# A change to a kernel

A Trainium2 kernel in raw Bass. Each change is traced through the code before it is run; then its result is given, and at the end why.

## The inputs

From the reference program:

~~~python
D_MODEL = 1024
BATCH = 1
SEQ = 256
DEPTH = 2
D_MIX = D_MODEL
SSD_INNER = D_MIX // 2
SSD_HEAD_DIM = 64
SSD_HEADS = SSD_INNER // SSD_HEAD_DIM
SSD_GROUPS = 2
SSD_STATE = 128
SSD_CONV = 4
SSD_CHUNK = 128
SSD_XBC = SSD_INNER + 2 * SSD_GROUPS * SSD_STATE
POOL_WIDTH = D_MIX // 4
POOL_GROUPS = 4
POOL_GROUP_DIM = POOL_WIDTH // POOL_GROUPS
ATTN_WIDTH = D_MIX - SSD_INNER - POOL_WIDTH
ATTN_HEAD_DIM = 64
ATTN_HEADS = ATTN_WIDTH // ATTN_HEAD_DIM
ROPE_DIM = ATTN_HEAD_DIM // 4
ROPE_THETA = 500000.0
MOBA_BLOCK = 256
MOBA_TOPK = 3
MOBA_QCHUNK = 64
D_FF = 2816
RMS_EPS = 1e-6
OFF_Z = 0
OFF_XBC = OFF_Z + SSD_INNER
OFF_DT = OFF_XBC + SSD_XBC
OFF_POOL = OFF_DT + SSD_HEADS
OFF_Q = OFF_POOL + POOL_WIDTH
OFF_K = OFF_Q + ATTN_WIDTH
OFF_V = OFF_K + ATTN_WIDTH
IN_COLS = OFF_V + ATTN_WIDTH
GRID_W = 64
CTX_LEN = 256
HEAD_DIM = 64
N_HEADS_A = 8
N_KV_A = 2
N_HEADS_B = 8
N_KV_B = 2
G_A = N_HEADS_A // N_KV_A
G_B = N_HEADS_B // N_KV_B
QA = N_HEADS_A * HEAD_DIM
def setup_inputs(seed=0):
    out = dict(first_inputs(seed))
    for name, value in second_inputs(seed + 1).items():
        if name != "x":
            out[name + "_2"] = value
    return out
def setup_inputs(seed=0):
    import zlib
    import numpy as np
    out = dict(_drawn_inputs(seed))
    spreads = {}
    factors = {'conv_b': 4.274,
     'ctx_2': 6.201,
     'ada_b_2': 4.182,
     'norm1_g_2': 3.318,
     'norm2_g_2': 3.616,
     'qnorm_a_2': 8.0,
     'knorm_a_2': 8.0,
     'qnorm_b_2': 8.0,
     'knorm_b_2': 8.0,
     'sink_b_2': 8.0}
    for name, (base, spread) in spreads.items():
        noise = np.random.default_rng([zlib.crc32(name.encode()), seed]).standard_normal(out[name].shape)
        drawn = base * np.exp(spread * noise) if base else spread * noise
        out[name] = jnp.asarray(drawn.astype(out[name].dtype))
    for name, factor in factors.items():
        out[name] = (out[name] * factor).astype(out[name].dtype)
    return out
~~~

## The kernel

This version passes the check below. Parts that the changes do not touch are left out, as marked.

~~~python
from contextlib import ExitStack, contextmanager
import numpy as np
import concourse.bass as bass
from concourse import mybir
F32 = mybir.dt.float32
F32R = mybir.dt.float32r
ACT = mybir.ActivationFunctionType
ALU = mybir.AluOpType
AX = mybir.AxisListType.X
P = 128
S = 256
NT = S // P
D = 1024
KD = D // P
DEPTH = 2
# ... lines 16 to 18 left out
FC = 256
FB = FC // P
N1 = F1 // FC
NX = FE // FC
NM = NE * NX
GC = 512
PIECE = 2048
EPS = 1e-6
NEG = -1e30
SSD_IN, HEADS, HP = 512, 8, 64
# ... lines 29 to 32 left out
NWIDE = NE - len(CAPS)
SLOTS = sum(CAPS)
OFFS = tuple(sum(CAPS[:i]) for i in range(len(CAPS)))
LAST = NE - 1
PLAIN = OFFS[-1]
RAWS = 4
ADA = 6 * D
AC = ADA // (2 * 8)
PER_TURN = {'act_ff1': {'a_done': 2,
# ... lines 42 to 56 left out
 'act_ffn': {'a_done': 2,
             'a_free': 2,
             'd_free': 2,
             'gu0': 2,
             'raw0': 32,
# ... lines 62 to 91 stand in the diff
             'ada_in1': 16,
             'ada_sum': 2,
# ... lines 94 to 98 left out
 'dve_ff2': {'ada_bias0': 16,
# ... lines 100 to 104 left out
             'hi': 6,
             'ht_hi': 2,
# ... lines 107 to 222 stand in the diff
        self.count = {}
# ... lines 224 to 227 left out
        for turn, label in self.loops:
# ... lines 229 to 233 left out
    def loop(self, engine, label, turns, start=0):
        before = dict(self.count)
        with engine.Fori(start, start + turns) as i:
            self.loops.append((i - start if start else i, label))
            yield i
            self.loops.pop()
        per = {k: v - before.get(k, 0) for k, v in self.count.items() if v != before.get(k, 0)}
        PER_TURN_SEEN[label] = per
        for k, v in per.items():
            self.count[k] = before.get(k, 0) + v * turns
# ... lines 244 to 265 left out
def build(nc, T, out, mods):
    ctx = ExitStack()
    with ctx:
# ... lines 269 to 276 left out
        sem = Sems()
# ... lines 278 to 280 left out
        x_hi, x_lo = sb("x_hi", [P, KD, S], F32R), sb("x_lo", [P, KD, S], F32R)
        ht_hi, ht_lo = sb("ht_hi", [P, FB, S], F32R), sb("ht_lo", [P, FB, S], F32R)
        res = sb("res", [P, NT, D])
        xn = sb("xn", [P, NT, D])
        gbc = sb("gbc", [P, D])
        gcol = sb("gcol", [P, 4, KD])
        sg = sb("sg", [P, NT, FC])
        hb = sb("hb", [P, NT, FC])
        st = sb("st", [P, 2, NT])
        ident = sb("ident", [P, P])
        epsc = sb("epsc", [P, 2])
        small = sb("small", [P, 256])
# ... lines 293 to 296 left out
        mod = sb("mod", [P, KD, S])
        cmask = sb("cmask", [P, 2 * P])
        qmask = sb("qmask", [P, 3 * P])
        rcnt = sb("rcnt", [P, 2, S])
# ... lines 301 to 318 left out
        psum = ctx.enter_context(nc.psum_tensor("psum", [P, 8, 512], F32))
        Y = psum[:, 0:4, :].rearrange("p (t h) n -> p t (h n)", t=NT)
        TB, MB = psum[:, 6, :], psum[:, 7, :]
        def f(ap):
            return ap.bitcast(F32)
# ... lines 324 to 339 left out
        arg = [area(1024, 4, 384), mod[:].rearrange("p k s -> p (k s)")[:, 0:1536].rearrange("p (h n) -> p h n", n=384)]
        cT = mod
        xdt = area(3104, NT, SSD_IN)
# ... lines 343 to 345 left out
        qkT = area(6688, 4, S)
        prob = [area(7712, 384), area(5152, 384)]
        pT = [area(8096, 384), area(5536, 384)]
# ... lines 349 to 355 left out
        dtc = small[:, 52:68].rearrange("p (t h) -> p t h", h=8)
        nacs = small[:, 68:84].rearrange("p (t h) -> p t h", h=8)
        qstat = small[:, 84:108].rearrange("p (c h t) -> p c h t", c=3, t=NT)
        rope = sb("rope", [P, NT, 16])
# ... lines 360 to 390 left out
        before, count_to = rpart(0, P), rpart(P, P)
# ... lines 392 to 425 left out
        def colsof(row):
            return row.rearrange("(k p) -> p k", p=P)
# ... lines 428 to 431 left out
        def _(sp):
# ... lines 433 to 438 left out
            def plain(w, c0, n):
                v = kview(w)
                for j in range(2):
                    dst = raw[:, j, 0:4 * n].rearrange("p (k n) -> p k n", n=n)
                    piece(j, v[:, 4 * j:4 * j + 4, bass.ds(c0, n)], dst)
            def gate_up(wg, wu, c0):
                for j, w in enumerate((wg, wu)):
                    piece(j, kview(w)[:, :, bass.ds(c0, FC)],
                          raw[:, j, :].rearrange("p (k n) -> p k n", n=FC))
# ... lines 448 to 456 stand in the diff
                        down(wd, i * FC)
                else:
                    sp.wait_ge(sem["res_ready"], seen("res_ready", ada[2] * NT))
                    sp.sem_inc(sem["sp_past_wait"], 1)
                    with seen.loop(sp, label, 4) as i:
                        for q in range(2):
                            sp.wait_ge(sem[f"ada_acc{q}"], seen(f"ada_acc{q}"))
                            sp.sem_inc(sem["sp_past_wait"], 1)
                            sp.dma_start(adaw[:, q], kview(ada[0])[:, :, bass.ds(i * 2 * AC + (ada[1] * 8 + q) * AC, AC)]
                                         ).then_inc(sem[f"ada_in{q}"], 16)
                            gate_up(wg, wu, i * 2 * FC + (2 + q) * FC)
                            down(wd, i * 2 * FC + q * FC)
# ... lines 469 to 483 stand in the diff
                    for j in range(2):
                        if c == 0:
                            sp.wait_ge(sem[f"split{j}"], seen(f"split{j}"))
                        else:
                            sp.wait_ge(sem[f"ctx_used{j}"], seen(f"ctx_used{j}"))
                        sp.sem_inc(sem["sp_past_wait"], 1)
# ... lines 490 to 492 left out
                for j in range(2):
# ... lines 494 to 507 stand in the diff
                plain(T["attn_w_out_2"][0], c * GC, GC)
            ffn("sp_ffn", T["ffn_w_gate_2"][0], T["ffn_w_up_2"][0], T["ffn_w_down_2"][0],
# ... lines 510 to 520 left out
            for n, (what, c) in enumerate(PIECES):
# ... lines 522 to 526 left out
                to, arrived = raws[n % RAWS], sem[f"m_raw{n % RAWS}"]
# ... lines 528 to 538 left out
        def _(pool):
# ... lines 540 to 544 left out
            def load(dst, src, name="consts"):
                pool.dma_start(dst, src, allow_slow_non_contiguous=True).then_inc(sem[name], 16)
            nc.gpsimd.memset(uw[0][:], 0.0).then_inc(sem["pool_zero"], 1)
            nc.gpsimd.memset(uw[1][:], 0.0).then_inc(sem["pool_zero"], 1)
            nc.gpsimd.memset(poolw[:], 0.0).then_inc(sem["pool_zero"], 1)
            nc.gpsimd.memset(gcol[:], 0.0).then_inc(sem["pool_zero"], 1)
            nc.gpsimd.memset(epsc[:, 0:1], EPS).then_inc(sem["pool_zero"], 1)
# ... lines 552 to 564 stand in the diff
                    for q in range(2):
                        pool.wait_ge(sem["ada_row"], seen("ada_bias_free"))
# ... lines 567 to 570 left out
                        pool.wait_ge(sem["ada_row"], seen("ada_row"))
# ... lines 572 to 576 left out
            def link(ins):
                ins.then_inc(sem["pool_step"], 1)
                pool.wait_ge(sem["pool_step"], seen("pool_step"))
            def gains_in():
                pool.wait_ge(sem["x_lo"], seen("x_lo", KD))
                pool.sem_inc(sem["pool_past_wait"], 1)
            def columns(cols):
                gains_in()
                for n, (i, src) in enumerate(cols):
                    pool.dma_start(gcol[:, i, 0:src.shape[1]], src, allow_slow_non_contiguous=True).then_inc(sem["gain"], 16)
            def row(src):
                pool.wait_ge(sem["res_ready"], seen("res_ready", NT))
                pool.sem_inc(sem["pool_past_wait"], 1)
                pool.dma_start(gbc[:], bc(src)).then_inc(sem["gain_row"], 16)
            def pool_branch(l):
                W = T["pool_w"][l]
                pool.wait_ge(sem["uq_out"], seen("uq_out"))
# ... lines 594 to 596 left out
                src, dst = a, b
                link(nc.gpsimd.tensor_copy(um[:], a[:, :, PAD:n]))
                for g in range(4):
# ... lines 600 to 606 left out
                    src, dst = dst, src
                nc.gpsimd.tensor_tensor(um[:], pm[:], um[:], ALU.subtract).then_inc(sem["pooled"], 1)
            def mixer_loads(l):
                for dst, src in [(convw, T["conv_w"][l].rearrange("j (c p) -> p j c", p=P)),
                                 (convb, T["conv_b"][l].rearrange("(c p) -> p c", p=P)),
                                 (dskip, bc(T["d_skip"][l])), (dtb, T["dt_bias"][l].unsqueeze(1)),
                                 (alog, T["a_log"][l].unsqueeze(1))] + [
# ... lines 614 to 621 stand in the diff
                columns([(0, colsof(T["mix_norm_pre"][l]))])
                row(T["mix_norm_post"][l])
                for c in range(2):
                    pool.dma_start(crow[c], T["ada_b_2"][0][bass.ds(l * D + c * GC, GC)].unsqueeze(0)).then_inc(sem["ctx_bias"], 16)
                pool_branch(l)
                for c in range(2):
                    pool.wait_ge(sem["ctx_row"], seen("ctx_row"))
                    pool.sem_inc(sem["pool_past_wait"], 1)
                    pool.dma_start(M[0, 0, bass.ds(l * D + c * GC, GC)].unsqueeze(0), crow[c]).then_inc(sem["ctx_stored"], 16)
# ... lines 631 to 633 left out
                nc.gpsimd.memset(gcol[:, 0, 6:8], 1.0).then_inc(sem["gain_one"], 1)
# ... lines 635 to 637 left out
                pool.wait_ge(sem["ctx_stored"], seen("ctx_stored", 32))
# ... lines 639 to 665 left out
        def _(pe):
            seen = Seen()
            seen.count.update({"split0": 1, "split1": 1, "split2": 1, "x_lo": 8, "ada_acc0": 1, "ada_acc1": 1})
            pe.sem_inc(sem["a_done"], 2)
# ... lines 670 to 675 left out
            def keep_busy(bank, n):
                for _ in range(n):
                    pe.matmul(bank[:, 0:P], ident[:], ident[:], start=True, stop=True)
            def split_in():
                for j in range(2):
                    pe.wait_ge(sem[f"split{j}"], seen(f"split{j}"))
# ... lines 682 to 692 stand in the diff
                for t in range(NT):
# ... lines 694 to 699 left out
                        ins.then_inc(sem["y0"], 1)
                if last:
                    ins.then_inc(sem["a_done"], 1)
# ... lines 703 to 714 left out
                    ins.then_inc(sem["a_done"], 1)
# ... lines 716 to 718 left out
            def gate_up():
                split_in()
                b = par[0]
                for t in range(NT):
                    for k in range(KD):
                        x_in(k)
                        wh, wl = (w[:, b, :, k * FC:(k + 1) * FC] for w in (a_hi, a_lo))
                        ins = mm3(psum[:, 4 + t, :].rearrange("p (a n) -> p a n", n=FC),
                                  x_hi[:, k, t * P:(t + 1) * P], x_lo[:, k, t * P:(t + 1) * P],
                                  wh, wl, k == 0, k == KD - 1)
                    ins.then_inc(sem["a_done"] if t else sem["gu0"], 1)
                par[0] ^= 1
# ... lines 731 to 733 left out
                    pe.wait_ge(sem["d_half"], seen("d_half"))
                else:
                    pe.wait_ge(sem["split2"], seen("split2"))
                pe.wait_ge(sem["ht"], seen("ht"))
# ... lines 738 to 741 left out
                        pe.wait_ge(sem["split2"], seen("split2"))
# ... lines 743 to 746 left out
                        ins.then_inc(sem["y0"], 1)
# ... lines 748 to 753 left out
                ins.then_inc(sem["t_psum"], 1)
            def column_sum(q):
                pe.wait_ge(sem[f"ada_acc{q}"], seen(f"ada_acc{q}"))
                pe.matmul(MB[0:1, 0:AC], ones[:], adaa[:, q, :], start=True, stop=True).then_inc(sem["ada_sum"], 1)
            def ffn(label, n, ada=False):
                gate_up(); turn_hidden()
                gate_up(); down(True, False)
                if ada:
                    column_sum(0)
                turn_hidden()
                with seen.loop(pe, label, (n - 3) // 2 - ada):
                    for q in range(2):
                        gate_up(); down(False, False)
                        if ada:
                            column_sum(1 - q)
                        turn_hidden()
                if ada:
                    gate_up(); down(False, False); column_sum(1); turn_hidden()
                    gate_up(); down(False, False); turn_hidden()
                for _ in range(1 + (n - 3) % 2):
                    gate_up(); down(False, False); turn_hidden()
                down(False, True)
# ... lines 776 to 854 left out
            def moe_spread(r):
                rows = summed(r)
                pe.wait_ge(sem["m_yc"], r - NWIDE + 1)
                for t in range(NT):
                    to = spread[0:rows, r - NWIDE, t * P:(t + 1) * P]
# ... lines 860 to 864 left out
            def moe_turn(c):
                wide, r, j = ORDER[c]
                to = psum[:, banks_of(c)[0], :]
# ... lines 868 to 878 left out
            def moe():
                moe_route()
                for c in range(NM):
# ... lines 882 to 884 left out
                    if c in SPREAD:
# ... lines 886 to 892 stand in the diff
                    for k in range(KD):
                        if t and k == KD // 2:
                            pe.wait_ge(sem["xn_ready"], seen("xn_ready"))
                        ins = pe.transpose(psum[:, k // 2, (k % 2) * S + t * P:(k % 2) * S + (t + 1) * P],
                                           xn[:, t, k * P:(k + 1) * P], ident[:])
# ... lines 898 to 904 stand in the diff
                split_in(); plain_tr([MB[0:8, 0:S]], 8)
                split_in(); plain_tr(halves((4, 5)), GC)
# ... lines 907 to 917 left out
                ins.then_inc(sem["dt_psum"], 1)
# ... lines 919 to 937 left out
                    ins.then_inc(sem["acs_psum"], 1)
# ... lines 939 to 945 left out
                    ins.then_inc(sem["ssd_psum"], 1)
# ... lines 947 to 952 left out
                ins.then_inc(sem["cb_psum"], 1)
# ... lines 954 to 957 left out
                ins.then_inc(sem["xs_psum"], 1)
# ... lines 959 to 969 left out
                ins.then_inc(sem["qk_psum"], 1)
                ssd(1)
                event("pooled")
                pe.wait_ge(sem["mix_par"], seen("mix_par", 16 * 9))
# ... lines 974 to 977 left out
                ins.then_inc(sem["pool_psum"], 1)
# ... lines 979 to 984 left out
                    ins.then_inc(sem["scores"], 1)
                event("pool_out")
                for h in range(5):
# ... lines 988 to 991 left out
                        ins.then_inc(sem["pT_psum"], 1)
                    if h:
# ... lines 994 to 997 left out
# ... lines 998 to 1013 stand in the diff
                    event("heads_out")
                split_in(); plain_tok([psum[:, b + t, :] for t in range(NT)], GC)
# ... lines 1016 to 1033 left out
            def scores(p):
# ... lines 1035 to 1057 left out
            for p in range(PAIRS):
# ... lines 1059 to 1064 left out
                for v in range(2):
# ... lines 1066 to 1068 left out
                    for j in range(4):
                        ins = pe.transpose(psum[:, 4 + v, j * P:(j + 1) * P], prob2[p % 2][:, v, j * P:(j + 1) * P], ident[:])
# ... lines 1071 to 1077 stand in the diff
            to_x(30)
            for c, b in enumerate((4, 2, 0, 6, 4, 2)):
# ... lines 1080 to 1086 stand in the diff
            split_in(); plain_tok([MB[:, t * NE:(t + 1) * NE] for t in range(NT)], NE)
            moe()
        @block.scalar
        def _(act):
# ... lines 1091 to 1093 left out
            def go(*a, **k):
                return nc.scalar.activation(*a, **k)
            def link(ins):
                ins.then_inc(sem["act_step"], 1)
                act.wait_ge(sem["act_step"], seen("act_step"))
            def event(name):
                act.wait_ge(sem[name], seen(name))
            def unit():
                act.wait_ge(sem["a_done"], seen("a_done"))
# ... lines 1103 to 1106 left out
                    act.wait_ge(sem["a_done"], seen("a_free"))
                act.wait_ge(sem[f"raw{j}"], seen(f"raw{j}", 16))
                go(a_hi[:, par[0], j, 0:n], raw[:, j, 0:n], ACT.Copy).then_inc(sem["hi"], 1)
                par[0] ^= j
            def split_a(n=PIECE):
                split_piece(0, n)
                split_piece(1, n)
            def split_d():
                act.wait_ge(sem["d_done"], seen("d_free"))
                act.wait_ge(sem["raw2"], seen("raw2", 16))
                go(d_hi[:], raw[:, 2, :], ACT.Copy).then_inc(sem["hi"], 1)
            def hidden_hi():
                event("t_psum")
                go(ht_hi[:].rearrange("p b s -> p (b s)"), TB, ACT.Copy).then_inc(sem["ht_hi"], 1)
            def period(u, ahead):
                if u:
                    hidden_hi()
                if ahead:
                    split_a(ahead)
                event("gu0")
                go(sg[:, 0, :], psum[:, 4, 0:FC], ACT.Silu).then_inc(sem["sg0"], 1)
                if u:
# ... lines 1129 to 1142 stand in the diff
                hidden_hi()
                go(d_hi[:, D:2 * D], raw[:, 2, D:2 * D], ACT.Copy).then_inc(sem["hi"], 1)
                table(ACT.Sqrt)
            def table(func):
                c = 1 + (ACT.Sqrt, ACT.Silu, ACT.Exp).index(func)
                go(warm[:, c:c + 1], warm[:, 0:1], func)
# ... lines 1149 to 1163 stand in the diff
                else:
                    unit()
            def ffn_done(n):
                def wait(t):
                    if t == 0:
                        event("y0")
# ... lines 1170 to 1182 stand in the diff
                    for c in range(c0, c0 + 4):
# ... lines 1184 to 1186 left out
                act.wait_ge(sem["mix_par"], seen("mix_par", 16 * 9))
# ... lines 1188 to 1191 left out
                go(dts[:, 3 * S:3 * S + 1], alog, ACT.Exp).then_inc(sem["soft"], 1)
                split_a(4 * GC)
                unit()
                go(xT[:, 4:8, CPAD:CPAD + S], psum[:, 4:6, :].rearrange("p b (h s) -> p (b h) s", s=S), ACT.Copy).then_inc(sem["bc_out"], 1)
                split_a(4 * GC)
                unit()
                go(xT[:, 0:4, CPAD:CPAD + S], psum[:, 0:2, :].rearrange("p b (h s) -> p (b h) s", s=S), ACT.Copy).then_inc(sem["xs_out"], 1)
# ... lines 1199 to 1201 left out
                go(uw[0][:, :, PAD:PAD + S], psum[:, 2, :].rearrange("p (c s) -> p c s", s=S), ACT.Copy).then_inc(sem["uq_out"], 1)
# ... lines 1203 to 1207 left out
                go(qk[:, :, 256:512], kv[:, :, 0:256], ACT.Copy).then_inc(sem["kv_out"], 1)
                conv_out("xs", 0)
                unit()
                go(zs, psum[:, 0:2, :], ACT.Silu).then_inc(sem["z_out"], 1)
                for g in range(2):
                    event("arg")
                    go(arg[g], arg[g], ACT.Exp).then_inc(sem["decay"], 1)
                event("qk_psum")
                go(qkT, psum[:, 2:4, :].rearrange("p b (h s) -> p (b h) s", s=S), ACT.Copy).then_inc(sem["qkT"], 1)
                event("pool_psum")
                go(xn[:, :, 512:768], MB.rearrange("p (t n) -> p t n", t=NT), ACT.Copy).then_inc(sem["pool_out"], 1)
# ... lines 1219 to 1229 left out
                    ins.then_inc(sem["probs"], 1)
                def pT_out(h):
                    event("pT_psum")
                    go(pT[h % 2], psum[:, h, 0:384], ACT.Copy).then_inc(sem["pT"], 1)
# ... lines 1234 to 1237 left out
                pT_out(2); pT_out(3)
# ... lines 1239 to 1268 stand in the diff
            for t in range(NT):
# ... lines 1270 to 1309 left out
            def exps(p):
                act.wait_ge(sem["amax2"], p + 1)
                h = heads_of(p)
                for v in range(2):
                    n = 2 * p + v
                    go(prob2[p % 2][:, v, :], psum[:, 2 * (p % 2) + v, :], ACT.Exp, scale=rms[:, h][:, v:v + 1], bias=sm2[:, 1, n:n + 1],
                       accum_out=sm2[:, 2, n:n + 1]).then_inc(sem["probs2"], 1)
# ... lines 1317 to 1350 left out
            unit()
# ... lines 1352 to 1358 stand in the diff
                    split_a()
# ... lines 1360 to 1377 left out
            def hi(n):
                what, c = PIECES[n]
                act.wait_ge(sem[f"m_raw{n % RAWS}"], 16 * (n // RAWS + 1))
                if what < 2:
                    if c > 1:
                        act.wait_ge(sem["m_half"], HALVES[c - 1])
                    to = a_hi[:, c % 2, what, :]
                else:
# ... lines 1386 to 1389 left out
                    to = down_hi[c % 2][:]
# ... lines 1391 to 1456 left out
        def _(dve):
# ... lines 1458 to 1470 left out
            def link(ins):
                ins.then_inc(sem["dve_step"], 1)
                dve.wait_ge(sem["dve_step"], seen("dve_step"))
            def event(name, n=1):
                dve.wait_ge(sem[name], seen(name, n))
# ... lines 1476 to 1484 left out
            def split_a(n=PIECE):
                split_piece(0, n)
                split_piece(1, n)
# ... lines 1488 to 1501 left out
            def period(u, ahead, scale=None, ada=None):
# ... lines 1503 to 1509 left out
                if ada is not None:
# ... lines 1511 to 1519 left out
                    ins.then_inc(sem[f"ada_acc{ada}"], 1)
                hidden(1, scale)
                if ada is not None:
# ... lines 1523 to 1537 stand in the diff
                event("hi")
                V.tensor_tensor(d_lo[:, D:2 * D], raw[:, 2, D:2 * D], f(d_hi[:, D:2 * D]), ALU.subtract).then_inc(sem["split2"], 1)
                unit_skip(n)
            def pre_norm(src=lambda t: res[:, t, :]):
                for t in range(NT):
                    event("root")
                    link(V.reciprocal(st[:, 1, t:t + 1], st[:, 1, t:t + 1]))
                    for c in (slice(0, D),) if t == 0 else (slice(0, D // 2), slice(D // 2, D)):
                        V.tensor_scalar(xn[:, t, c], src(t)[:, c], st[:, 1, t:t + 1], None, ALU.mult).then_inc(sem["xn_ready"], 1)
            def to_x(n_gain=1, extra=None):
                event("gain", 16 * n_gain)
                if extra:
                    event(extra)
                V.scalar_tensor_tensor(gcol[:, 3, :], gcol[:, 2, :], 1.0, gcol[:, 0, :], ALU.add, ALU.mult).then_inc(sem["scale"], 1)
# ... lines 1552 to 1561 stand in the diff
                    event("y0")
                else:
                    unit()
            def ffn_done(n):
                def wait(t):
                    if t == 0:
                        event("y0")
                    else:
                        dve.wait_ge(sem["d_done"], seen("y_done", n))
                return wait
            def post_norm(wait, normed=True):
                event("gain_row", 16)
# ... lines 1574 to 1586 stand in the diff
                a, b = dts[:, 0:S], dts[:, S:2 * S]
# ... lines 1588 to 1595 left out
                def taps(name, c0):
                    for j in range(4):
                        for c in range(c0, c0 + 4):
                            src = xT[:, c, j:j + S]
# ... lines 1600 to 1668 left out
                scale = 64.0 ** -0.5
# ... lines 1670 to 1697 left out
                V.tensor_copy(mark(), epsc[:, 0:1]).then_inc(sem["xn_ready"], 3)
                to_x(2, "gain_one")
                split_a()
# ... lines 1701 to 1720 stand in the diff
                return V.tensor_tensor(x, x, rms[:, c:c + n].unsqueeze(2).broadcast_to([P, n, 64]), ALU.mult)
# ... lines 1722 to 1733 left out
            def turned_q(y):
                event("q_gained")
# ... lines 1736 to 1742 stand in the diff
            V.tensor_scalar(nsink, nsink, -1.0, None, ALU.mult)
            V.tensor_copy(band_r[:], band[:])
            V.tensor_copy(ident_r, ident[:]).then_inc(sem["band_r"], 1)
# ... lines 1746 to 1794 left out
            def normed(p):
# ... lines 1796 to 1827 left out
            unit_skip()
# ... lines 1829 to 1835 stand in the diff
            V.memset(zT[:, :, S + 1:S + 2], 0.0)
# ... lines 1837 to 2034 left out
def kernel(**inputs):
# ... lines 2036 to 2044 left out
    T = {}
    for name, a in arrays.items():
        T[name] = nc.dram_tensor(f"in_{name}", a.shape, F32, kind="ExternalInput").ap()
# ... lines 2048 to 2052 left out
~~~

## The check

Each version is built for the chip and then run in the instruction-level simulator with its race detector on. The run must end, and the outputs must be finite and agree with the reference within bounds. A version can fail by a data race, a semaphore race, a deadlock, NaN or inf, wrong values, a read of memory that it has not written, or a refusal by the build. The simulator fills memory that was never written with NaN and refuses most reads of bytes that still belong to an earlier tile. The race detector takes semaphore waits and drains, with what follows from them, as order. Queue order serves between TensorE's matmuls and transposes, except in the row-tile case below; on another engine it does not order a compute instruction's write after an earlier compute instruction's read, whatever the distance. It also counts as data races, when nothing orders them, two engines on one PSUM bank and 32-partition quadrant, reads included; two matmuls from different row tiles of one tiling mode into one bank and quadrant; and two Pool instructions in which different Q7 cores both read or both write the same 16 partitions, the cores being counted from each operand's start partition. A wait on an engine's compute instruction covers its earlier compute instructions. Most reads of SBUF or PSUM bytes last written under another tensor's name are refused, padding included.

## Change 1, to the kernel above

~~~diff
--- before.py
+++ after.py
@@ -62,30 +62,6 @@
              'raw1': 32,
              'raw2': 32,
              't_psum': 2},
- 'act_layer': {'a_done': 30,
-               'a_free': 30,
-               'act_step': 16,
-               'amax': 4,
-               'arg': 2,
-               'ctx_stored': 32,
-               'd_free': 22,
-               'gated': 1,
-               'gu0': 22,
-               'mix_par': 144,
-               'pT_psum': 4,
-               'pool_psum': 1,
-               'qk_psum': 1,
-               'raw0': 512,
-               'raw1': 512,
-               'raw2': 352,
-               'res_ready': 6,
-               'scale': 4,
-               't_psum': 22,
-               'taps_bc': 1,
-               'taps_xs': 1,
-               'xt_psum': 16,
-               'y0': 3,
-               'y_done': 22},
  'dve_ff1': {'ada_bias0': 16,
              'ada_bias1': 16,
              'ada_in0': 16,
@@ -107,116 +83,14 @@
              'sg0': 2,
              'sg1': 2},
  'dve_ffn': {'hi': 6, 'ht_hi': 2, 'sg0': 2, 'sg1': 2},
- 'dve_layer': {'a_done': 30,
-               'acs_psum': 2,
-               'ada_bias0': 128,
-               'ada_bias1': 128,
-               'ada_in0': 128,
-               'ada_in1': 128,
-               'ada_sum': 16,
-               'bc_out': 1,
-               'cb_psum': 1,
-               'ctx_bias': 32,
-               'ctx_used1': 2,
-               'decay': 2,
-               'dt_psum': 1,
-               'dve_step': 186,
-               'gain': 80,
-               'gain_one': 1,
-               'gain_row': 48,
-               'hi': 84,
-               'ht_hi': 22,
-               'kv_out': 1,
-               'mix_par': 144,
-               'pT_psum': 4,
-               'pool_out': 1,
-               'probs': 4,
-               'pv_psum': 4,
-               'root': 14,
-               'scores': 4,
-               'sg0': 22,
-               'sg1': 22,
-               'silu_c': 1,
-               'soft': 1,
-               'ssd_psum': 2,
-               'x_hi': 32,
-               'xs_out': 1,
-               'xs_psum': 1,
-               'y0': 3,
-               'y_done': 22},
- 'pe_ff1': {'ada_acc0': 1,
-            'ada_acc1': 1,
-            'h0': 2,
-            'h1': 2,
-            'ht': 2,
-            'split0': 2,
-            'split1': 2,
-            'split2': 2},
- 'pe_ff2': {'ada_acc0': 1,
-            'ada_acc1': 1,
-            'h0': 2,
-            'h1': 2,
-            'ht': 2,
-            'split0': 2,
-            'split1': 2,
-            'split2': 2},
+ 'pe_ff1': {'ada_acc0': 1, 'ada_acc1': 1, 'h0': 2, 'h1': 2, 'ht': 2, 'split0': 2, 'split1': 2, 'split2': 2},
+ 'pe_ff2': {'ada_acc0': 1, 'ada_acc1': 1, 'h0': 2, 'h1': 2, 'ht': 2, 'split0': 2, 'split1': 2, 'split2': 2},
  'pe_ffn': {'h0': 2, 'h1': 2, 'ht': 2, 'split0': 2, 'split1': 2, 'split2': 2},
- 'pe_layer': {'acs_rows': 1,
-              'ada_acc0': 8,
-              'ada_acc1': 8,
-              'arg': 2,
-              'bc_out': 1,
-              'conv_bc': 1,
-              'conv_xs': 1,
-              'ctx_row': 2,
-              'd_half': 2,
-              'dtc': 1,
-              'h0': 22,
-              'h1': 22,
-              'ht': 22,
-              'kv_out': 1,
-              'mix_par': 144,
-              'pT': 4,
-              'pool_out': 1,
-              'pooled': 1,
-              'probs': 4,
-              'qkT': 1,
-              'raw0': 512,
-              'raw1': 512,
-              'roped': 1,
-              'seg': 2,
-              'split0': 30,
-              'split1': 30,
-              'split2': 22,
-              'uq_out': 1,
-              'x_lo': 32,
-              'xdt': 1,
-              'xn_ready': 12,
-              'xs_out': 1,
-              'z_out': 1},
  'pool_ada1': {'ada_bias_free': 2, 'ada_row': 2, 'ada_stored0': 16, 'ada_stored1': 16},
  'pool_ada2': {'ada_bias_free': 2, 'ada_row': 2, 'ada_stored0': 16, 'ada_stored1': 16},
- 'pool_layer': {'ada_bias_free': 16,
-                'ada_row': 16,
-                'ada_stored0': 128,
-                'ada_stored1': 128,
-                'ctx_row': 2,
-                'ctx_stored': 32,
-                'pool_step': 9,
-                'res_ready': 6,
-                'uq_out': 1,
-                'x_lo': 32},
  'sp_ff1': {'ada_acc0': 1, 'ada_acc1': 1, 'split0': 2, 'split1': 2, 'split2': 2},
  'sp_ff2': {'ada_acc0': 1, 'ada_acc1': 1, 'split0': 2, 'split1': 2, 'split2': 2},
- 'sp_ffn': {'split0': 1, 'split1': 1, 'split2': 1},
- 'sp_layer': {'ada_acc0': 8,
-              'ada_acc1': 8,
-              'ctx_used0': 2,
-              'ctx_used1': 2,
-              'res_ready': 6,
-              'split0': 30,
-              'split1': 30,
-              'split2': 22}}
+ 'sp_ffn': {'split0': 1, 'split1': 1, 'split2': 1}}
 PER_TURN_SEEN = {}
 class Seen:
     def __init__(self):
@@ -448,9 +322,10 @@
             def down(wd, c0):
                 piece(2, wd[bass.ds(c0, FC), :].rearrange("(b p) n -> p b n", p=P),
                       raw[:, 2, :].rearrange("p (b n) -> p b n", n=D))
-            def ffn(label, wg, wu, wd, after=(), ada=None):
-                gate_up(wg, wu, 0)
-                gate_up(wg, wu, FC)
+            def ffn(label, wg, wu, wd, after, ada=None, loaded=False):
+                if not loaded:
+                    gate_up(wg, wu, 0)
+                    gate_up(wg, wu, FC)
                 if ada is None:
                     with seen.loop(sp, label, N1 - 2) as i:
                         gate_up(wg, wu, i * FC + 2 * FC)
@@ -469,15 +344,14 @@
                     gate_up(wg, wu, (N1 - 1) * FC)
                     down(wd, (N1 - 3) * FC)
                 for n in (N1 - 2, N1 - 1):
-                    if after:
-                        after[n - N1 + 2]()
+                    after[n - N1 + 2]()
                     down(wd, n * FC)
             def layer(l):
                 W = {k: T[k][l] for k in ("ff1_w_gate", "ff1_w_up", "ff1_w_down", "w_in", "w_out",
                                           "ff2_w_gate", "ff2_w_up", "ff2_w_down")}
                 ffn("sp_ff1", W["ff1_w_gate"], W["ff1_w_up"], W["ff1_w_down"],
                     [lambda: plain(W["w_in"], *IN_UNITS[0]), lambda: plain(W["w_in"], *IN_UNITS[1])],
-                    ada=(T["ada_w_2"][l], 0, 1))
+                    ada=(T["ada_w_2"][l], 0, 1), loaded=l > 0)
                 for u in IN_UNITS[2:]:
                     plain(W["w_in"], *u)
                 for c in range(2):
@@ -494,14 +368,17 @@
                     piece(j, kview(W["w_out"])[:, 4 * j:4 * j + 4, 0:GC],
                           raw[:, j, :].rearrange("p (k n) -> p k n", n=GC), f"ctx_used{j}")
                 plain(W["w_out"], GC, GC)
-                ffn("sp_ff2", W["ff2_w_gate"], W["ff2_w_up"], W["ff2_w_down"],
-                    ada=(T["ada_w_2"][l], 1, 2))
+                if l + 1 < DEPTH:
+                    first = [lambda: gate_up(T["ff1_w_gate"][l + 1], T["ff1_w_up"][l + 1], 0),
+                             lambda: gate_up(T["ff1_w_gate"][l + 1], T["ff1_w_up"][l + 1], FC)]
+                else:
+                    first = [lambda: plain(T["attn_w_in_2"][0], 0, GC), lambda: plain(T["attn_w_in_2"][0], GC, GC)]
+                ffn("sp_ff2", W["ff2_w_gate"], W["ff2_w_up"], W["ff2_w_down"], first, ada=(T["ada_w_2"][l], 1, 2))
             sp.dma_start(res[:], T["x"][0].rearrange("(t p) n -> p t n", p=P)).then_inc(sem["x_in"], 16)
-            with seen.loop(sp, "sp_layer", DEPTH) as l:
+            for l in range(DEPTH):
                 layer(l)
             wi = T["attn_w_in_2"][0]
-            for c in range(3):
-                plain(wi, c * GC, GC)
+            plain(wi, 2 * GC, GC)
             plain(wi, 512, 256)
             plain(wi, 1280, 256)
             for c in range(2):
@@ -552,13 +429,14 @@
             nc.gpsimd.memset(epsc[:, 1:2], 4 * EPS).then_inc(sem["pool_zero"], 1)
             nc.gpsimd.memset(ones[:], 1.0).then_inc(sem["pool_zero"], 1)
             nc.gpsimd.memset(warm[:], 1.0).then_inc(sem["pool_zero"], 1)
-            CONSTS = [(ident[:], T["c_ident"]), (cmask[:, 0:S], T["c_cmask"]), (qmask[:], T["c_qmask"]),
-                      (rope[:], T["c_rope"]), (rcnt[:], T["c_rcnt"]),
-                      (small[:, 128:136], colsof(T["c_ctx_2"])), (small[:, 136:144], colsof(T["c_2"][0]))]
+            CONSTS = [(small[:, 128:136], colsof(T["c_ctx_2"])), (small[:, 136:144], colsof(T["c_2"][0])),
+                      (cmask[:, 0:S], T["c_cmask"]), (qmask[:], T["c_qmask"]), (rope[:], T["c_rope"]), (rcnt[:], T["c_rcnt"])]
+            load(ident[:], T["c_ident"], "ident_in")
+            pool.wait_ge(sem["pool_zero"], 8)
+            pool.dma_start(gcol[:, 0, 0:KD], colsof(T["ff1_norm_pre"][0]), allow_slow_non_contiguous=True).then_inc(sem["gain"], 16)
             for dst, src in CONSTS:
                 load(dst, src)
             pool.wait_ge(sem["consts"], 16 * len(CONSTS))
-            pool.wait_ge(sem["pool_zero"], 8)
             pool.sem_inc(sem["consts_in"], 1)
             def modulation(l, label, half):
                 with seen.loop(pool, label, 4) as i:
@@ -614,8 +492,11 @@
                                  (poolw[64 * (g % 2):64 * (g % 2) + 64, g // 2, 64 * (g % 2):64 * (g % 2) + 64],
                                   T["pool_w"][l, g]) for g in range(4)]:
                     pool.dma_start(dst, src, allow_slow_non_contiguous=True).then_inc(sem["mix_par"], 16)
-            with seen.loop(pool, "pool_layer", DEPTH) as l:
-                columns([(0, colsof(T["ff1_norm_pre"][l]))])
+            for l in range(DEPTH):
+                if l == 0:
+                    gains_in()
+                else:
+                    columns([(0, colsof(T["ff1_norm_pre"][l]))])
                 row(T["ff1_norm_post"][l])
                 mixer_loads(l)
                 modulation(l, "pool_ada1", 0)
@@ -682,11 +563,12 @@
             def wview(n):
                 b = par[0]
                 return [w[:, b, :, 0:4 * n].rearrange("p j (k n) -> p j k n", n=n) for w in (a_hi, a_lo)]
-            fresh = [False]
+            fresh = [0]
             def x_in(k):
-                if fresh[0]:
-                    pe.wait_ge(sem["x_lo"], seen("x_lo"))
-                    fresh[0] = k < KD - 1
+                if fresh[0] and (fresh[0] == 1 or k % 2 == 0):
+                    pe.wait_ge(sem["x_lo"], seen("x_lo", fresh[0]))
+                if k == KD - 1:
+                    fresh[0] = 0
             def plain_tok(outs, n, c0=0, w=None, last=True, rows=False):
                 w = w or n
                 wh, wl = wview(n)
@@ -886,7 +768,7 @@
                         moe_spread(SPREAD[c])
                     moe_turn(c)
                 moe_down(NM - 1)
-            def to_x(busy=0, after=5):
+            def to_x(busy=0, after=5, step=1):
                 keep_busy(TB, busy)
                 for t in range(NT):
                     pe.wait_ge(sem["xn_ready"], seen("xn_ready"))
@@ -898,7 +780,7 @@
                         if t and k % 2:
                             ins.then_inc(sem["xt_psum"], 1)
                 keep_busy(TB, after)
-                fresh[0] = True
+                fresh[0] = step
             def event(name):
                 pe.wait_ge(sem[name], seen(name))
             def mixer():
@@ -998,16 +880,16 @@
                         ins = pe.matmul(MB[:, 256 + o:320 + o], p[:, 2 * P:3 * P], v[:, 1], start=False, stop=True)
                         ins.then_inc(sem["pv_psum"], 1)
                 event("ctx_row")
-                to_x(5)
+                to_x(5, step=2)
                 for c in range(2):
                     split_in()
                     plain_tok([psum[:, 2 * t + c, :] for t in range(NT)], GC, rows=c == 1)
-            event("consts_in")
+            pe.wait_ge(sem["ident_in"], 16)
             pe.wait_ge(sem["pool_zero"], 8)
-            with seen.loop(pe, "pe_layer", DEPTH):
+            for l in range(DEPTH):
                 to_x(); ffn("pe_ff1", N1, True)
-                to_x(30); mixer()
-                to_x(20); ffn("pe_ff2", N1, True); keep_busy(TB, 30)
+                to_x(16); mixer()
+                to_x(12); ffn("pe_ff2", N1, True); keep_busy(TB, 16)
             to_x()
             for n, b in enumerate((4, 6, 4)):
                 if n == 2:
@@ -1071,7 +953,7 @@
                     ins.then_inc(sem["pT2_psum"], 1)
             pe.wait_ge(sem["pT2"], 2 * PAIRS)
             values(PAIRS - 2); values(PAIRS - 1)
-            fresh[0] = True
+            fresh[0] = 1
             for c in range(2):
                 split_in(); plain_tok([psum[:, 2 * t + c, :] for t in range(NT)], GC, rows=c == 1)
             to_x(20); ffn("pe_ffn", N1)
@@ -1080,7 +962,7 @@
                 if c >= 4:
                     event("conv_free")
                 split_in(); plain_tr(halves((b, b + 1)), GC)
-            fresh[0] = True
+            fresh[0] = 1
             for c in range(2):
                 split_in(); plain_tok([psum[:, 2 * t + c, :] for t in range(NT)], GC, rows=c == 1)
             to_x(14)
@@ -1129,14 +1011,15 @@
                     split_d()
                 unit()
                 go(sg[:, 1, :], psum[:, 5, 0:FC], ACT.Silu).then_inc(sem["sg1"], 1)
-            def ffn(label, n, nxt):
-                period(0, PIECE)
+            def ffn(label, n, nxt, split=False):
+                period(0, None if split else PIECE)
                 with seen.loop(act, label, (n - 2) // 2):
                     for _ in range(2):
                         period(1, PIECE)
                 if n % 2:
                     period(1, PIECE)
                 period(1, nxt)
+                split_a()
                 act.wait_ge(sem["d_done"], seen("d_free"))
                 act.wait_ge(sem["raw2"], seen("raw2", 16))
                 go(d_hi[:, 0:D], raw[:, 2, 0:D], ACT.Copy).then_inc(sem["hi"], 1)
@@ -1149,15 +1032,17 @@
             def root(t, width, double):
                 go(st[:, 1, t:t + 1], st[:, 0, t:t + 1], ACT.Sqrt, scale=(4.0 if double else 1.0) / width,
                    bias=epsc[:, 1:2] if double else epsc[:, 0:1]).then_inc(sem["root"], 1)
-            def norm_rows(src, wait, double=False):
+            squared = mod[:].rearrange("p k s -> p (k s)")[:, 0:D]
+            def norm_rows(src, wait, double=False, to=lambda t: xn[:, t, :], done="act_step"):
                 for t in range(NT):
                     wait(t)
-                    link(go(xn[:, t, :], src(t), ACT.Square, accum_out=st[:, 0, t:t + 1]))
+                    go(to(t), src(t), ACT.Square, accum_out=st[:, 0, t:t + 1]).then_inc(sem[done], 1)
+                    act.wait_ge(sem[done], seen(done))
                     root(t, D, double)
             def pre_norm(src=lambda t: res[:, t, :], wait=lambda t: event("res_ready")):
                 norm_rows(src, wait)
             def post_norm(wait, double=False):
-                norm_rows(lambda t: Y[:, t, :], wait, double)
+                norm_rows(lambda t: Y[:, t, :], wait, double, lambda t: squared, "y_squared")
             def rows_done(t):
                 if t == 0:
                     event("y0")
@@ -1170,13 +1055,16 @@
                     else:
                         act.wait_ge(sem["d_done"], seen("y_done", n))
                 return wait
-            def to_x():
+            def to_x(shifted=True):
                 event("scale")
                 for k in range(KD):
                     if k % 2 == 0:
                         event("xt_psum")
-                    go(x_hi[:, k, :], psum[:, k // 2, (k % 2) * S:(k % 2) * S + S], ACT.Identity,
-                       bias=gcol[:, 1, k:k + 1], scale=gcol[:, 3, k:k + 1]).then_inc(sem["x_hi"], 1)
+                    both = dict(bias=gcol[:, 1, k:k + 1], scale=gcol[:, 3, k:k + 1])
+                    ins = go(x_hi[:, k, :], psum[:, k // 2, (k % 2) * S:(k % 2) * S + S], ACT.Identity, **both)
+                    if shifted and k % 2:
+                        ins = go(mod[:, k, :], psum[:, k // 2, (k % 2) * S:(k % 2) * S + S], ACT.Identity, **both)
+                    ins.then_inc(sem["x_hi"], 1)
             def mixer():
                 def conv_out(name, c0):
                     event(f"taps_{name}")
@@ -1239,30 +1127,29 @@
                 for t in range(NT):
                     root(t, SSD_IN, False)
                 act.wait_ge(sem["ctx_stored"], seen("ctx_stored", 32))
-                to_x()
+                to_x(False)
                 split_a()
             act.wait_ge(sem["pool_zero"], 8)
             table(ACT.Sqrt)
-            split_a()
-            with seen.loop(act, "act_layer", DEPTH):
-                pre_norm(); to_x()
+            for l in range(DEPTH):
+                pre_norm()
+                if l == 0:
+                    split_a()
+                to_x(False)
                 act.wait_ge(sem["consts_in"], 1)
                 go(cs[:].rearrange("p k r -> p r k"), small[:, 128:144].rearrange("p (r k) -> p r k", k=KD), ACT.Silu).then_inc(sem["silu_c"], 1)
-                ffn("act_ff1", N1, 4 * 8)
-                split_a(4 * GC)
+                ffn("act_ff1", N1, 4 * 8, l > 0)
                 post_norm(ffn_done(N1), True)
-                pre_norm(); to_x(); mixer()
+                pre_norm(); to_x(False); mixer()
                 unit()
                 split_a()
                 post_norm(rows_done)
-                pre_norm(); to_x(); table(ACT.Silu); ffn("act_ff2", N1, None)
-                split_a()
+                pre_norm(); to_x(False); table(ACT.Silu); ffn("act_ff2", N1, PIECE)
                 post_norm(ffn_done(N1), True)
             q5 = qq.rearrange("p t (y g v d) -> p t y v g d", y=2, v=2, d=64)
             def heads(ap):
                 return ap.rearrange("p (g d) -> p g d", d=64)
             pre_norm(); to_x()
-            split_a()
             act.wait_ge(sem["ctx_in"], 16)
             pre_norm(lambda t: ctxr[:, t, :], lambda t: None)
             unit()
@@ -1352,7 +1239,6 @@
             split_a()
             unit()
             pre_norm(); to_x(); table(ACT.Silu); ffn("act_ffn", N1, PIECE)
-            split_a()
             pre_norm(); to_x()
             for half in range(2):
                 if half:
@@ -1523,15 +1409,16 @@
                     event("ada_sum")
                     event(f"ada_bias{ada}", 16)
                     V.tensor_tensor(adar[:, ada, :], MB[0:1, 0:AC], adar[:, ada, :], ALU.add).then_inc(sem["ada_row"], 1)
-            def ffn(label, n, nxt, scale=None, ada=False):
+            def ffn(label, n, nxt, scale=None, ada=False, split=False):
                 s = scale or (lambda u: None)
-                period(0, PIECE, s(0))
+                period(0, None if split else PIECE, s(0))
                 with seen.loop(dve, label, (n - 2) // 2) as i:
                     for q in range(2):
                         period(1, PIECE, s(i * 2 + (1 + q)), q if ada else None)
                 if n % 2:
                     period(1, PIECE, s(n - 2))
                 period(1, nxt, s(n - 1))
+                split_a()
                 event("hi")
                 V.tensor_tensor(d_lo[:, 0:D], raw[:, 2, 0:D], f(d_hi[:, 0:D]), ALU.subtract).then_inc(sem["d_half"], 1)
                 hidden_lo()
@@ -1552,10 +1439,13 @@
                 for pair in range(KD // 2):
                     event("x_hi", 2)
                     for k in (2 * pair, 2 * pair + 1):
-                        V.tensor_scalar(mod[:, k, :], psum[:, k // 2, (k % 2) * S:(k % 2) * S + S], gcol[:, 3, k:k + 1],
-                                        gcol[:, 1, k:k + 1], ALU.mult, ALU.add).then_inc(sem["dve_step"], 1)
-                    for k in (2 * pair, 2 * pair + 1):
-                        event("dve_step")
+                        of = psum[:, k // 2, (k % 2) * S:(k % 2) * S + S]
+                        if n_gain < 3:
+                            V.scalar_tensor_tensor(x_lo[:, k, :], of, gcol[:, 3, k:k + 1], f(x_hi[:, k, :]),
+                                                   ALU.mult, ALU.subtract).then_inc(sem["x_lo"], 1)
+                            continue
+                        if k % 2 == 0:
+                            link(V.tensor_scalar(mod[:, k, :], of, gcol[:, 3, k:k + 1], gcol[:, 1, k:k + 1], ALU.mult, ALU.add))
                         V.tensor_tensor(x_lo[:, k, :], mod[:, k, :], f(x_hi[:, k, :]), ALU.subtract).then_inc(sem["x_lo"], 1)
             def rows_done(t):
                 if t == 0:
@@ -1574,13 +1464,15 @@
                 for t in range(NT):
                     wait(t)
                     if normed:
+                        event("y_squared")
+                    link(V.tensor_tensor(xn[:, t, :], Y[:, t, :], gbc[:], ALU.mult))
+                    if normed:
                         event("root")
                         link(V.reciprocal(st[:, 1, t:t + 1], st[:, 1, t:t + 1]))
-                        ins = V.scalar_tensor_tensor(xn[:, t, :], Y[:, t, :], st[:, 1, t:t + 1], gbc[:], ALU.mult, ALU.mult)
+                        ins = V.scalar_tensor_tensor(res[:, t, :], xn[:, t, :], st[:, 1, t:t + 1], res[:, t, :], ALU.mult, ALU.add)
                     else:
-                        ins = V.tensor_tensor(xn[:, t, :], Y[:, t, :], gbc[:], ALU.mult)
-                    link(ins)
-                    V.tensor_tensor(res[:, t, :], res[:, t, :], xn[:, t, :], ALU.add).then_inc(sem["res_ready"], 1)
+                        ins = V.tensor_tensor(res[:, t, :], res[:, t, :], xn[:, t, :], ALU.add)
+                    ins.then_inc(sem["res_ready"], 1)
             def mixer():
                 event("mix_par", 16 * 9)
                 event("soft")
@@ -1701,20 +1593,20 @@
             dve.wait_ge(sem["x_in"], 16)
             V.tensor_copy(mark(), res[:, 0, 0:1]).then_inc(sem["res_ready"], NT)
             dve.wait_ge(sem["pool_zero"], 8)
-            split_a()
-            with seen.loop(dve, "dve_layer", DEPTH):
-                pre_norm(); to_x()
+            for l in range(DEPTH):
+                pre_norm()
+                if l == 0:
+                    split_a()
+                to_x()
                 dve.wait_ge(sem["consts_in"], 1)
                 event("silu_c")
-                ffn("dve_ff1", N1, 4 * 8, ada=True)
-                split_a(4 * GC)
+                ffn("dve_ff1", N1, 4 * 8, ada=True, split=l > 0)
                 post_norm(ffn_done(N1))
                 pre_norm(); to_x(); mixer()
                 unit_skip()
                 split_a()
                 post_norm(rows_done)
-                pre_norm(); to_x(); ffn("dve_ff2", N1, None, ada=True)
-                split_a()
+                pre_norm(); to_x(); ffn("dve_ff2", N1, PIECE, ada=True)
                 post_norm(ffn_done(N1))
             def scaled(x, n, c):
                 x = x.rearrange("p t (h d) -> p (t h) d", d=64)
@@ -1736,7 +1628,6 @@
                 for t in range(NT):
                     link(turned(qq[:, t, y * 512:(y + 1) * 512], t, 8))
             pre_norm(); to_x(3)
-            split_a()
             pre_norm(lambda t: ctxr[:, t, :])
             event("att_in", 16 * 10)
             split_a()
@@ -1829,7 +1720,6 @@
             split_a()
             post_norm(rows_done, False)
             pre_norm(); to_x(3); ffn("dve_ffn", N1, PIECE)
-            split_a()
             post_norm(ffn_done(N1), False)
             pre_norm(); to_x(3)
             V.memset(zT[:, :, 0:1], 0.0)
~~~

### Trace

1. Hunks in order.
   - `PER_TURN` loses its layer tables.
   - SP `ffn` gains `loaded`, always calls `after`, and ff2 prefetches the next two units.
   - Layer loops become Python loops.
   - Pool loads `ident` on `ident_in` and sends the first gain early.
   - PE `fresh` becomes a step of 1 or 2; the `keep_busy` counts shrink.
   - ACT and DVE `ffn` take in a trailing `split_a()`; ff1 gets `split`.
   - ACT `post_norm` squares into `mod` and increments `y_squared`.
   - ACT `to_x` writes odd `mod[:, k]`; DVE `to_x` takes `x_lo` straight from PSUM when `n_gain < 3`.
   - DVE `post_norm` multiplies by `gbc` before the root.

2. Do SP's units match the splits? N1 = 11. SP issues g0, g1, then in 4 turns g2..g9, then g10, and then after0, down9, after1, down10. ACT, layer 0: `split_a()` after `pre_norm` takes g0 and `period(0, PIECE)` takes g1. Eight looped periods and the odd one take g2..g10, `period(1, 4 * 8)` takes IN_UNITS[0], and the new `split_a()` takes IN_UNITS[1], formerly split just after `ffn` (4*GC = 2048 = PIECE). In ff2, after0 and after1 are the next g0 and g1, and layer 1 has `loaded=True` with `period(0, None)`. After layer 1 they are attention units 0 and 1; SP then sends only `2 * GC`, and the `split_a()` after `to_x` is gone on both engines. `sp_ffn` still hands over its continued argument, and its trailing split also moved inside. The sequences agree.

3. Can the moved `split_a()` deadlock? after1's load sits behind down9, which waits for the `split2` of down8, done in the previous period. It also needs after0's splits, done in the last period. ACT's `a_free` for after1 needs gate_up 10 finished, and ACT has just passed `unit()` for it. PE needs no later hidden tile for that. down10 needs down9's `split2`, also in the last period. ACT increments `hi` for two pieces and then the first half of `d_hi`; DVE runs `split_a()` and then `event("hi")`, the same order. No cycle.

4. SP at layer 1 waits `res_ready` for 6 + 2 = 8: the initial 2 and three post_norms of 2. The last of them needs no later SP transfer. Closed.

5. Constants. `CONSTS` has six entries and Pool waits 96. `pool_zero` counts uw0, uw1, poolw, gcol, two epsc, ones and warm = 8, waited before the DMA into `gcol[:, 0]`. That DMA gives `gain` 16, and layer 0 calls only `gains_in()`, so the totals of `gain`, `x_lo` and `pool_past_wait` keep. PE waits `ident_in` 16. Does PE read another constant without `consts_in`? DVE and ACT wait for it before the first `ffn`, and PE's later events follow from them.

6. DVE `to_x` with `n_gain < 3`: `x_lo = of * gcol3 - x_hi`, with no shift. `gcol` is zeroed and the layers load only row 0 (plus the 1.0 in columns 6:8), so ACT's bias is 0 and the values agree. One operand is in PSUM and one in SBUF, which is legal. `gcol3` is ordered through `scale`, ACT and `x_hi`.

7. Now `x_lo` for k=0 is incremented before DVE reads bank 0 for k=1. Can PE write bank 0 in between? ff1 and ff2 begin in banks 4 and 5; the mixer begins in MB, bank 7. The output projection begins with `psum[:, 2 * t + c]`, bank 0, and there `to_x(5, step=2)` makes k=0 wait for two increments: both reads of bank 0 are then over. Steps at k = 0, 2, 4, 6 sum to 8, and `fresh[0] = 0` follows at k=7. t=1 writes bank 2 after all eight. The PSUM page of the Trainium skill makes same-bank, same-quadrant access by two engines a collision, so this step is essential, and it is present.

8. With `n_gain == 3`, DVE waits two `x_hi`, links its even `mod` write and uses ACT's odd one. ACT's increment sits on the `mod` write, after the `x_hi` write, and covers it. The count stays 8. The odd `x_lo` does not touch PSUM, so step 1 is safe for the attention start as well.

9. `post_norm`. Y t=0 is banks 0,1 and t=1 is banks 2,3. ACT squares t=0 and increments `y_squared`; DVE waits for it and then reads banks 0,1 while ACT may read 2,3. For t=1, DVE waits for the second increment. No shared bank. PE's next transposes write all four banks after `xn_ready`, which DVE issues after both linked Y reads; `y_squared` covers ACT.

10. Who else uses `mod[:, 0:4]`? Within the layers, `arg[1]` and `cT`. ACT's square follows `y0`, behind PE's projection, behind `x_lo`, after the mixer's use of `arg`. Two squares on ACT are separated by its own `y_squared` wait. DVE has waited for both increments before any later write of `mod`. `adaw` loads run after `res_ready`, when the former `to_x` wrote all of `mod`, so the passing code already had both live together.

11. `xn` and `st`. DVE writes `xn[t]` from Y, links, reads it with `st[:, 1, t]` and then increments `res_ready`; ACT's next square into `xn[t]` and root wait for that. PE's old transposes precede through `xt_psum`, `x_hi`. The result Y·g·r + res equals the former formula. In the `normed=False` form there is no square and DVE does not wait `y_squared`; ACT's printed calls there have no `post_norm`.

12. `gbc` is reloaded after `res_ready`, after the linked multiply. The inner loop bodies keep their counts, so the remaining `PER_TURN` rows hold: `act_ffn` `raw0` 32 is two splits. The body of `Sems` is left out; two added names rest on it.

13. Forecast. The riskiest new access is DVE's direct read of PSUM bank 0 for k=1 beside PE's first projection matmul, closed by `to_x(5, step=2)` with `seen("x_lo", fresh[0])`. The ACT squares in `mod` are closed by `event("y_squared")`. The split order matches on SP, ACT, DVE and PE. No fault was found; what remains is hidden lines.

Verdict before the run: it passes the check (chance of passing: 86 in 100).

### Result

The version passed the check. It also gave the right result on a Trainium2 chip.

## Why change 1 passed

A near version failed with a data race:

~~~text
PsumBankConflict: PSUM bank conflict (core 0): DVE READ(psum) and the earlier Activation READ(psum) both use PSUM bank 0, partitions 0-31, and nothing orders them: the earlier instruction is Activation instruction #9 and engine DVE is only synchronized with Activation instructions through #8.
Prior Instruction I-15478 : ACT Activation out=[dt.float32r@x_hi_set+256:[[2048, 128], [1, 256]]] in=[dt.float32@psum_set+256:[[4096, 128], [1, 256]], dt.float32@gcol_set+9:[[32, 128], [1, 1]], dt.float32@gcol_set+25:[[32, 128], [1, 1]], 0] func=ActivationFunctionType.Identity  update:S[x_hi]++1
[cut]
~~~

From that version to this one (the hunks that bear on the fault; 2 others are left out):

~~~diff
--- before.py
+++ after.py
@@ -564,9 +564,10 @@
                 b = par[0]
                 return [w[:, b, :, 0:4 * n].rearrange("p j (k n) -> p j k n", n=n) for w in (a_hi, a_lo)]
-            fresh = [False]
+            fresh = [0]
             def x_in(k):
-                if fresh[0]:
-                    pe.wait_ge(sem["x_lo"], seen("x_lo"))
-                    fresh[0] = k < KD - 1
+                if fresh[0] and (fresh[0] == 1 or k % 2 == 0):
+                    pe.wait_ge(sem["x_lo"], seen("x_lo", fresh[0]))
+                if k == KD - 1:
+                    fresh[0] = 0
             def plain_tok(outs, n, c0=0, w=None, last=True, rows=False):
                 w = w or n
@@ -768,5 +769,5 @@
                     moe_turn(c)
                 moe_down(NM - 1)
-            def to_x(busy=0, after=5):
+            def to_x(busy=0, after=5, step=1):
                 keep_busy(TB, busy)
                 for t in range(NT):
@@ -780,5 +781,5 @@
                             ins.then_inc(sem["xt_psum"], 1)
                 keep_busy(TB, after)
-                fresh[0] = True
+                fresh[0] = step
             def event(name):
                 pe.wait_ge(sem[name], seen(name))
@@ -880,5 +881,5 @@
                         ins.then_inc(sem["pv_psum"], 1)
                 event("ctx_row")
-                to_x(5)
+                to_x(5, step=2)
                 for c in range(2):
                     split_in()
@@ -1033,13 +1034,14 @@
                    bias=epsc[:, 1:2] if double else epsc[:, 0:1]).then_inc(sem["root"], 1)
             squared = mod[:].rearrange("p k s -> p (k s)")[:, 0:D]
-            def norm_rows(src, wait, double=False, to=lambda t: xn[:, t, :]):
+            def norm_rows(src, wait, double=False, to=lambda t: xn[:, t, :], done="act_step"):
                 for t in range(NT):
                     wait(t)
-                    link(go(to(t), src(t), ACT.Square, accum_out=st[:, 0, t:t + 1]))
+                    go(to(t), src(t), ACT.Square, accum_out=st[:, 0, t:t + 1]).then_inc(sem[done], 1)
+                    act.wait_ge(sem[done], seen(done))
                     root(t, D, double)
             def pre_norm(src=lambda t: res[:, t, :], wait=lambda t: event("res_ready")):
                 norm_rows(src, wait)
             def post_norm(wait, double=False):
-                norm_rows(lambda t: Y[:, t, :], wait, double, lambda t: squared)
+                norm_rows(lambda t: Y[:, t, :], wait, double, lambda t: squared, "y_squared")
             def rows_done(t):
                 if t == 0:
@@ -1435,14 +1437,15 @@
                     event(extra)
                 V.scalar_tensor_tensor(gcol[:, 3, :], gcol[:, 2, :], 1.0, gcol[:, 0, :], ALU.add, ALU.mult).then_inc(sem["scale"], 1)
-                for k in range(KD):
-                    event("x_hi")
-                    of = psum[:, k // 2, (k % 2) * S:(k % 2) * S + S]
-                    if n_gain < 3:
-                        V.scalar_tensor_tensor(x_lo[:, k, :], of, gcol[:, 3, k:k + 1], f(x_hi[:, k, :]),
-                                               ALU.mult, ALU.subtract).then_inc(sem["x_lo"], 1)
-                        continue
-                    if k % 2 == 0:
-                        link(V.tensor_scalar(mod[:, k, :], of, gcol[:, 3, k:k + 1], gcol[:, 1, k:k + 1], ALU.mult, ALU.add))
-                    V.tensor_tensor(x_lo[:, k, :], mod[:, k, :], f(x_hi[:, k, :]), ALU.subtract).then_inc(sem["x_lo"], 1)
+                for pair in range(KD // 2):
+                    event("x_hi", 2)
+                    for k in (2 * pair, 2 * pair + 1):
+                        of = psum[:, k // 2, (k % 2) * S:(k % 2) * S + S]
+                        if n_gain < 3:
+                            V.scalar_tensor_tensor(x_lo[:, k, :], of, gcol[:, 3, k:k + 1], f(x_hi[:, k, :]),
+                                                   ALU.mult, ALU.subtract).then_inc(sem["x_lo"], 1)
+                            continue
+                        if k % 2 == 0:
+                            link(V.tensor_scalar(mod[:, k, :], of, gcol[:, 3, k:k + 1], gcol[:, 1, k:k + 1], ALU.mult, ALU.add))
+                        V.tensor_tensor(x_lo[:, k, :], mod[:, k, :], f(x_hi[:, k, :]), ALU.subtract).then_inc(sem["x_lo"], 1)
             def rows_done(t):
                 if t == 0:
@@ -1461,4 +1464,6 @@
                 for t in range(NT):
                     wait(t)
+                    if normed:
+                        event("y_squared")
                     link(V.tensor_tensor(xn[:, t, :], Y[:, t, :], gbc[:], ALU.mult))
                     if normed:
~~~

The tightest place is the direct PSUM read in DVE `to_x`. Slices k=0 and k=1 share bank 0 (`psum[:, k // 2, ...]`), and ACT reads both to make `x_hi`. In the near version DVE waited `event("x_hi")` once per k, so it could read bank 0 for k=0 while ACT was still reading k=1.

The message fits: ACT #9 reads `psum_set+256` and writes `x_hi_set+256`, which is k=1, and DVE is synchronized only through #8, which is k=0. It gives only DVE's read and bank; that this is the k=0 `scalar_tensor_tensor` is likely.

The passing version keeps `event("x_hi", 2)` before either read of the pair, so ACT has finished the bank. The rule, that two engines' reads of one bank and quadrant collide, comes from the message and from the Trainium skill's page on PSUM.

The same rule is met twice more. `event("y_squared")` keeps DVE's multiply of `Y` behind ACT's square. `to_x(5, step=2)` makes PE wait for two `x_lo` before it writes bank 0, since DVE now reads PSUM again for k=1 after the first increment. Neither omission has a run that isolates it: not run.

The trace in hindsight. The forecast was right. Steps 7 and 9 closed PE against DVE on bank 0 and ACT against DVE on `Y`. What the near run tripped on, ACT against DVE inside one `x_hi` pair, was not examined for `n_gain < 3`: step 8 names the wait for two `x_hi` only under `n_gain == 3`, and step 6 uses `x_hi` only to order `gcol3`. Step 10 rests on left-out lines for where `adaw` lies, step 6 on them for other `gcol` writes, and step 12 on the body of `Sems`. The pass settles that the two new semaphore names are accepted and that the split order does not hang; the chip run separately gave the right result.

To carry over. When a change makes an engine read PSUM directly in a loop that another engine also reads, check per bank, not per slice, that the wait covers every access of the other engine to that bank. Then check that the increment releasing a later writer comes after the last read of the bank.
